# A change to a kernel

A Trainium2 kernel in Tile for eight cores. Each change is traced through the code before it is run; then its result is given, and at the end why.

## The inputs

From the reference program:

~~~python
D_MODEL = 1024
BATCH = 1
SEQ = 256
DEPTH = 2
CHUNK = 64
Q_BLOCK = 128
EPS = 1e-6
A_HEADS = 8
A_NOPE = 64
A_ROPE = 32
A_VDIM = 64
A_QLORA = 256
A_KVLORA = 128
ROPE_THETA = 10000.0
B_HEADS = 4
B_DIM = 64
POOL_WINDOWS = (2, 4, 8, 16)
POOL_CH = 64
A_WIDTH = A_HEADS * A_VDIM
B_WIDTH = B_HEADS * B_DIM
C_WIDTH = len(POOL_WINDOWS) * POOL_CH
D_MIX = A_WIDTH + B_WIDTH + C_WIDTH
A_IN = A_QLORA + A_KVLORA + A_ROPE
B_IN = 3 * B_WIDTH
D_IN = A_IN + B_IN + C_WIDTH
N_GROUPS = 4
EXPERTS_PER_GROUP = 8
TOP_K_INNER = 2
D_EXPERT = 256
kernel_name = 'hybrid_mla_stickbreak_pool_hmoe'
_drawn_inputs = setup_float32
def setup_float32(seed: int = 0) -> dict:
    key = jax.random.key(0)
    ks = jax.random.split(key, 20)
    L, D = DEPTH, D_MODEL
    def nrm(k, shape, fan_in):
        return jax.random.normal(k, shape, jnp.float32) * (fan_in ** -0.5)
    def gain(k, shape):
        return 1.0 + 0.02 * jax.random.normal(k, shape, jnp.float32)
    return {
        'x': jax.random.normal(ks[0], (BATCH, SEQ, D), jnp.float32),
        'norm1_g': gain(ks[1], (L, D)),
        'w_in': nrm(ks[2], (L, D, D_IN), D),
        'q_norm_g': gain(ks[3], (L, A_QLORA)),
        'w_uq': nrm(ks[4], (L, A_QLORA, A_HEADS * (A_NOPE + A_ROPE)), A_QLORA),
        'kv_norm_g': gain(ks[5], (L, A_KVLORA)),
        'w_ukv': nrm(ks[6], (L, A_KVLORA, A_HEADS * (A_NOPE + A_VDIM)), A_KVLORA),
        'pool_w': nrm(ks[7], (L, len(POOL_WINDOWS), POOL_CH, POOL_CH), POOL_CH),
        'pool_scale': gain(ks[8], (L, C_WIDTH)),
        'w_out': nrm(ks[9], (L, D_MIX, D), D_MIX),
        'norm2_g': gain(ks[10], (L, D)),
        'w_group': nrm(ks[11], (L, D, N_GROUPS), D),
        'b_group': 0.01 * jax.random.normal(ks[12], (L, N_GROUPS), jnp.float32),
        'w_expert': nrm(ks[13], (L, D, N_GROUPS * EXPERTS_PER_GROUP), D),
        'b_expert': 0.01 * jax.random.normal(ks[14], (L, N_GROUPS * EXPERTS_PER_GROUP), jnp.float32),
        'w_gate': nrm(ks[15], (L, N_GROUPS, EXPERTS_PER_GROUP, D, D_EXPERT), D),
        'w_up': nrm(ks[16], (L, N_GROUPS, EXPERTS_PER_GROUP, D, D_EXPERT), D),
        'w_down': nrm(ks[17], (L, N_GROUPS, EXPERTS_PER_GROUP, D_EXPERT, D), D_EXPERT),
        'final_g': gain(ks[18], (D,)),
    }
def setup_float32(seed=0):
    import zlib
    import numpy as np
    out = dict(_drawn_inputs(seed))
    spreads = {}
    factors = {'q_norm_g': 8.0, 'kv_norm_g': 2.823, 'b_group': 3.026, 'final_g': 8.481, 'b_expert': 3.218}
    for name, (base, spread) in spreads.items():
        noise = np.random.default_rng([zlib.crc32(name.encode()), seed]).standard_normal(out[name].shape)
        drawn = base * np.exp(spread * noise) if base else spread * noise
        out[name] = __import__('jax').numpy.asarray(drawn.astype(out[name].dtype))
    for name, factor in factors.items():
        out[name] = (out[name] * factor).astype(out[name].dtype)
    return out
def setup_inputs():
    return {k: jnp.asarray(v).astype(jnp.bfloat16) for k, v in setup_float32(0).items()}
~~~

## The kernel

This version passes the check below. Parts that the changes do not touch are left out, as marked.

~~~python
import numpy as np
import concourse.bass as bass
from concourse import mybir
BF = mybir.dt.bfloat16
F16 = mybir.dt.float16
F32 = mybir.dt.float32
U16 = mybir.dt.uint16
ALU = mybir.AluOpType
ACT = mybir.ActivationFunctionType
AX = mybir.AxisListType
ALLC = ("core_a", "core_b", "hbm")
# ... lines 12 to 17 stand in the diff
        "w_ukv": (None, None, ALLC),
        "w_out": (None, None, ALLC),
# ... lines 20 to 28 left out
for _n, _w in (("ident", 128), ("nident", 128), ("ident_big", 128), ("mneg", 128), ("lneg", 128), ("neg8", 128),
               ("utri", 128), ("ones", 128), ("iota1", 32)):
# ... lines 31 to 33 left out
def _consts():
    p = np.arange(128)[:, None]
    c = np.arange(128)[None, :]
    a = np.zeros((128, C16_W), np.float16)
    def put(n, v):
        a[:, C16[n][0]:C16[n][1]] = v
    put("ident", p == c)
    put("nident", -1.0 * (p == c))
    put("ident_big", BIG * (p == c))
# ... lines 43 to 51 stand in the diff
        t = np.arange(256)
        full = ((t[None, :] - t[:, None] >= 0) & (t[None, :] - t[:, None] < w)) / np.minimum(t + 1.0, w)[None, :]
        full = full - np.eye(256)
        wm[g, :, 0:256] = full[0:128]
        wm[g, :, 256:384] = full[128:256, 128:256]
    pos = np.arange(256, dtype=np.float32)
    inv = 10000.0 ** (-np.arange(0, 32, 2, dtype=np.float32) / 32)
    ang = inv[:, None] * pos[None, :]
    cos, sin = np.cos(ang), np.sin(ang)
# ... lines 61 to 67 stand in the diff
    mk[0, 0] = -BIG * (t < 64)
    mk[1, 0] = -BIG * ((t >= 128) & (t < 192))
    mk[0, 1] = BIG * ((t >= 64) & (t < 128))
    mk[1, 1] = BIG * (t >= 192)
    return a, es, wm, f32c, mk
def kernel(tc, ins, outs):
    nc = tc.nc
    a16, es_np, wm_np, f32_np, mk_np = _consts()
    cc_d = nc.inline_tensor(np.concatenate([a16.view(np.uint16), f32_np.view(np.uint16)], 1), name="cc")
    es_d = nc.inline_tensor(es_np, name="es")
# ... lines 78 to 80 left out
    idb_d = nc.inline_tensor(np.eye(128).astype(ml_dtypes.bfloat16), name="idb")
# ... lines 82 to 84 left out
    with tc.sbuf_pool(name="cst", bufs=1) as cp, tc.sbuf_pool(name="wk", bufs=1) as wk, tc.sbuf_pool(name="wp", bufs=6) as wp, \
# ... lines 86 to 89 left out
        def psB(shape=(128, 512), dt=F32):
            return ppb.tile(list(shape), dt, tag="psb", name="psb")
        x = ins["x"]
        xt = cp.tile([128, 2, 1024], BF, name="xt")
        xo = cp.tile([32, 1024], BF, name="xo")
        xsl = cp.tile([128, 2, 128], BF, name="xsl")
        idb = cp.tile([128, 128], BF, name="idb")
        cct = cp.tile([128, C16_W + 520], U16, name="cct")
        c16 = cct[:, 0:C16_W].bitcast(F16)
        cf = cct[:, C16_W:C16_W + 520].bitcast(F32)
        es = cp.tile([32, 1024], F16, name="es")
        rows1 = cp.tile([16, 128], BF, name="rows1")
        rows2 = cp.tile([32, 128], BF, name="rows2")
        rowsq = cp.tile([8, 128], BF, name="rowsq")
        wA = [cp.tile([128, 8, 672], BF, name=f"wA{l}") for l in range(2)]
        pid = nc.sync.partition_id()
        nc.scalar.dma_start(out=idb[:], in_=idb_d[:, :])
        nc.scalar.dma_start(out=rows1[:], in_=ins["norm1_g"].rearrange("l (k p) -> (l k) p", p=128))
        nc.sync.dma_start(out=xo[:], in_=x[0, bass.ds(nc.sync.snap(pid * 32), 32), :])
# ... lines 109 to 113 left out
        nc.scalar.preload_act_table_set("natural_log_exp_and_others")
        nc.scalar.dma_start(out=rowsq[0:4, :], in_=ins["q_norm_g"].rearrange("l (k p) -> (l k) p", p=128))
        nc.scalar.dma_start(out=rowsq[4:6, :], in_=ins["kv_norm_g"].rearrange("l (k p) -> (l k) p", p=128))
        warm = cp.tile([128, 512], BF, name="warm")
# ... lines 118 to 127 stand in the diff
        epst = {}
        for key, v in (("1", EPS), ("k", EPS * EPS), ("q", 96 * EPS * EPS), ("1024", 1024 * EPS)):
            epst[key] = cp.tile([128, 1], F32, name=f"eps{key}")
            nc.gpsimd.memset(epst[key][:], v)
        def keep_warm(n, after=None):
            pw_ = psB()
            for i in range(n):
# ... lines 135 to 140 stand in the diff
        wo = [cp.tile([128, 8, 128], BF, name=f"wo{l}") for l in range(2)]
        wr = [cp.tile([128, 36], BF, name=f"wr{l}") for l in range(2)]
        wrf = [cp.tile([128, 36], F32, name=f"wrf{l}") for l in range(2)]
        pw = [cp.tile([64, 32], BF, name=f"pw{l}") for l in range(2)]
        bias = cp.tile([128, 2, 36], BF, name="bias")
        wgu = [[None] * 4 for l in range(2)]
        wd = [cp.tile([128, 4, 2, 1024], BF, name=f"wd{l}") for l in range(2)]
        gbc = cp.tile([128, 128], BF, name="gbc")
        wmt = cp.tile([128, 384], F16, name="wmt")
        qk = [cp.tile([98, 2, 256], (F32, F16)[l], name=f"qk{l}") for l in range(2)]
# ... lines 151 to 157 left out
        def gate(n, behind):
            tc.add_manual_dep(bulk[n], behind.ins.name, SYNC, reason="bulk pacing behind an exchange")
        def load_attn(l):
# ... lines 161 to 164 left out
            for a, b in ((wA[l][:, :, 448:512], w[:, :, bass.ds(hb * 64 + 416, 64)]),
                         (wA[l][:, :, 512:576], w[:, :, bass.ds(hb * 64 + 672, 64)]),
                         (wA[l][:, :, 576:608], w[:, :, bass.ds(pid * 32 + 928, 32)]),
                         (wA[l][:, :, 608:672], w[:, :, bass.ds(hb * 64 + 1184, 64)])):
# ... lines 169 to 172 left out
        def load_small(l, eng):
            eng.dma_start(out=wuq[l][:, :, 0:96], in_=ins["w_uq"][l].rearrange("(k p) c -> p k c", p=128))
            eng.dma_start(out=wukv[l][:], in_=ins["w_ukv"][l])
        def swaps(l):
# ... lines 177 to 179 left out
            e.tensor_copy(wuq[l][:, :, 96:112], wuq[l][:, :, 80:96])
            e.tensor_copy(wuq[l][:, :, 112:128], wuq[l][:, :, 64:80])
        def load_small2(l, eng, eng2):
            nc.sync.dma_start(out=pw[l][:], in_=ins["pool_w"][l, bass.ds(hb, 1), :, bass.ds((pid % 2) * 32, 32)].rearrange("a c d -> (a c) d"))
# ... lines 184 to 187 left out
            eng2.dma_start(out=wr[l][:, 0:32], in_=ins["w_expert"][l])
            eng2.dma_start(out=wr[l][:, 32:36], in_=ins["w_group"][l])
# ... lines 190 to 210 left out
        nc.sync.dma_start(out=xsl[:], in_=x[0, :, bass.ds(nc.sync.snap(pid * 128), 128)].rearrange("(t p) d -> p t d", p=128))
        pq_(out=bias[:, :, 0:32], in_=ins["b_expert"][:, :].unsqueeze(0).broadcast_to([128, 2, 32]))
        pq_(out=bias[:, :, 32:36], in_=ins["b_group"][:, :].unsqueeze(0).broadcast_to([128, 2, 4]))
        pq_(out=es[:], in_=es_d[:, :])
# ... lines 215 to 219 left out
        nc.sync.dma_start(out=gbc[:], in_=ins["final_g"][bass.ds(nc.sync.snap(pid * 128), 128)].unsqueeze(0).broadcast_to([128, 128]))
        load_moe(1)
        def C(n, rows=128):
            return c16[0:rows, C16[n][0]:C16[n][1]]
        gp = ps((128, 1024), BF)
# ... lines 225 to 227 left out
        def act(o, i, f, **kw):
            return nc.scalar.activation(o, i, f, **kw)
        def rsq(o, i, key, scale=1.0, n=128):
            act(o, i, ACT.Ln, bias=epst[key][0:n, :], scale=scale)
            return act(o, o, ACT.Exp, scale=-0.5)
        xg = cp.tile([128, 8, 256], F16, name="xg0")
        x_all = cp.tile([128, 8, 2, 128], F16, name="x_all")
        nxt = cp.tile([128, 8, 256], F16, name="nxt")
        ssq_all = cp.tile([128, 8, 2], F32, name="ssq_all")
        PT = cp.tile([128, 8, 256], F16, name="PT")
        ssq = wk.tile([128, 2], F32, name="ssq")
        junk = PT[:, 0:4, :].rearrange("p r t -> p (r t)")
        def load_x(k2, e):
            tp = ps((128, 1024), BF)
            for t in range(2):
                for kk in range(2):
                    k = 2 * k2 + kk
                    nc.tensor.transpose(tp[:, kk * 256 + t * 128:kk * 256 + t * 128 + 128], xt[:, t, k * 128:(k + 1) * 128], idb[:])
            for kk in range(2):
                k = 2 * k2 + kk
                src = tp[:, kk * 256:kk * 256 + 256]
                if e == 0:
                    act(xg[:, k, :], src, ACT.Copy, scale=g1c[:, k:k + 1])
                else:
                    nc.vector.tensor_scalar_mul(xg[:, k, :], src, g1c[:, k:k + 1])
        def square_x(t):
            act(junk, xt[:, t, :], ACT.Square, accum_out=ssq[:, t:t + 1])
# ... lines 255 to 257 left out
        gsl = cp.tile([128, 4], F32, name="gsl")
        def prep_gains():
            gp2 = psB((128, 1024), BF)
            nc.tensor.transpose(gp2[:, 0:32], rows2[:], idb[0:32, 0:32])
# ... lines 262 to 272 stand in the diff
            nc.vector.tensor_scalar_mul(gcq[:, 0:4], gq_p[:, 0:4], 96 ** -0.5)
            nc.vector.tensor_copy(gcq[:, 4:6], gq_p[:, 4:6])
        xres = [cp.tile([128, 256], F32, name=f"xres{i}") for i in range(2)]
        xr16 = [cp.tile([128, 256], F16, name="xr16")] * 2
        every = cp.tile([128, 8, 256], F16, name="every")
        lg_all = cp.tile([128, 8, 74], F32, name="lg_all")
        rec = cp.tile([128, 8, 128], F16, name="rec")
        va = cp.tile([128, 2, 128], F16, name="va")
        lat = cp.tile([128, 8, 32], F16, name="lat")
        nc.gpsimd.memset(va[:], 1.0)
        nc.gpsimd.memset(lat[:], 0.0)
        def gather(dst, src, pat, how="repeat"):
            with tc.collective(replica_groups=G8, shared_outs=[dst], sems=1) as cc:
                (recv,) = cc.sems
# ... lines 287 to 295 stand in the diff
        for l in range(2):
# ... lines 297 to 314 stand in the diff
                i = 0
                for xx in parts:
                    for k in range(8):
                        nc.tensor.matmul(p[:, 0:256], wA[l][:, k, c0:c0 + 128], xx[:, k, :], start=(i == 0), stop=(i == n - 1))
                        i += 1
                return p
            qkl = qk[l]
            ch = wk.tile([128, 3, 256], F16, name="ch")
            sq = wk.tile([128, 3, 256], F16, name="sq")
            def latent(p, c):
                g = gcq[:, 4 + l:5 + l] if c == 2 else gcq[:, 2 * l + c:2 * l + c + 1]
                nc.vector.tensor_scalar_mul(ch[:, c, :], p[:, 0:256], g)
                act(sq[:, c, :], p[:, 0:256], ACT.Square, scale=0.25)
            one = (hi,)
            if l == 0:
                xoT = wk.tile([128, 8, 32], F32, name="xoT")
                xop = wk.tile([128, 2, 8, 32], F16, name="xop")
                sqo = wk.tile([128, 8, 32], BF, name="sqo")
                tpo = psB((128, 1024), BF)
                for k in range(8):
                    nc.tensor.transpose(tpo[:, k * 32:k * 32 + 32], xo[:, k * 128:k * 128 + 128], idb[0:32, 0:32])
                tpv = tpo[:, 0:256].rearrange("p (k t) -> p k t", k=8)
                nc.vector.tensor_tensor(xoT[:], tpv, g1c[:, 0:8].unsqueeze(2).broadcast_to([128, 8, 32]), ALU.mult)
# ... lines 338 to 343 stand in the diff
                r1 = wk.tile([128, 32], F32, name="r1")
                rsq(r1[:], px[:, 0:32], "1", scale=1.0 / 1024)
                cols = (256, 0, 128, 384)
                pl = psB()
                for h in range(2):
                    for j in range(4):
# ... lines 350 to 369 stand in the diff
                nc.vector.tensor_tensor(kr_t[:], ca[0:64, 3, :], cf[0:64, bass.ds(nc.vector.snap(pid_v * 32), 32)], ALU.mult)
                kr_f = wk.tile([32, 32], F32, name="kr_f")
                nc.vector.tensor_tensor(kr_f[:], kr_t[0:32, :], kr_t[32:64, :], ALU.add)
                nc.vector.tensor_copy(lat[0:32, 6, :], kr_f[:])
# ... lines 374 to 396 stand in the diff
                nc.tensor.matmul(z[:, 0:256], bqk[64:128, 1, 0:128], bqk[64:128, 0, 0:256], start=True, stop=False, skip_group_check=True)
                nc.tensor.matmul(z[:, 256:384], bqk[64:128, 1, 128:256], bqk[64:128, 0, 128:256], start=False, stop=False, skip_group_check=True)
                nc.tensor.matmul(z[:, 0:128], C("ident_big"), C("mneg"), start=False, stop=False, skip_group_check=True)
                nc.tensor.matmul(z[:, 256:384], C("ident_big"), C("mneg"), start=False, stop=True, skip_group_check=True)
            vu = wk.tile([128, 2, 96], F16, name="vu")
            def proj_vu():
                pvu = psB()
# ... lines 404 to 407 left out
                for t in range(2):
                    act(vu[:, t, :], pvu[:, t * 96:t * 96 + 96], ACT.Copy, scale=rt_tok[:, t:t + 1])
            csq = wk.tile([128, 256], F32, name="csq")
            if l == 0:
                p4 = proj(384, one)
                nc.vector.tensor_tensor(bqk[64:128, 0, :], p4[64:128, 0:256], rbc[64:128, :], ALU.mult)
                p5 = proj(512, one)
                nc.vector.tensor_tensor(bqk[64:128, 1, :], p5[0:64, 0:256], rbc[0:64, :], ALU.mult)
# ... lines 416 to 422 stand in the diff
                pv = ps()
                for t in range(2):
                    for e in range(4):
                        nc.tensor.matmul(pv[32 * e:32 * e + 32, t * 64:t * 64 + 64], la[:, 4 * t + e, 0, :], wukv[l][:, 64:128], start=True, stop=True,
                                         tile_position=(0, 32 * e))
                nc.vector.tensor_tensor(qkl[64:96, 1, :].rearrange("p (r t) -> p r t", r=8), la[0:32, :, 6, :], la[0:32, :, 7, :], ALU.add)
                nc.vector.tensor_tensor(csq[64:128, :], pq[64:128, 0:256], cf[64:128, 0:256], ALU.mult)
# ... lines 430 to 436 stand in the diff
                nc.tensor.matmul(pkb[0:64, 0:256], ec[:, 0, 0:64], dgef, start=False, stop=True)
                pk = psB()
# ... lines 439 to 450 stand in the diff
                nc.tensor.matmul(pqb[:, 0:256], ec[:, 1, :], dgef, start=False, stop=True)
                pq = ps()
                for c in range(2):
# ... lines 454 to 467 stand in the diff
            nc.tensor.matmul(sc[:, 128:384], qTl[:, 128:256], kTl[:, 0:256], start=True, stop=True)
# ... lines 469 to 474 stand in the diff
            az = wk.tile([128, 384], F16, name="az")
            act(ez[:], z[:, 0:384], ACT.Exp, scale=0.125)
            nc.vector.tensor_scalar_min(ez[:], ez[:], float(2.0 ** 60))
            act(lz[:], ez[:], ACT.Ln, bias=1.0)
            mx = wk.tile([128, 2], F32, name="mx")
            dgm = wk.tile([128, 2, 128], BF, name="dgm")
            for t in range(2):
                a, b = ((0, 128), (128, 384))[t]
                nc.vector.tensor_reduce(mx[:, t:t + 1], sc[:, a:b], AX.X, ALU.max)
                nc.vector.tensor_scalar_mul(dgm[:, t, :], C("nident"), mx[:, t:t + 1])
# ... lines 485 to 488 left out
            else:
                pv = ps()
                for t in range(2):
                    nc.tensor.matmul(pv[:, 128 + t:129 + t], sq[:, 2, t * 128:t * 128 + 128], C("ones")[:, 0:1], start=True, stop=False)
# ... lines 493 to 495 left out
                rsq(rk[:], pv[:, 128:130], "k", scale=0.125)
# ... lines 497 to 499 left out
            nc.tensor.matmul(sT[:, 0:256], onesbb[:], dgmf, start=False, stop=False, skip_group_check=True)
            nc.tensor.matmul(sT[:, 256:384], onesbb[:], dgmf[:, 128:256], start=False, stop=True, skip_group_check=True)
            pT = wk.tile([128, 384], F16, name="pT")
            act(pT[:], sT[:, 0:384], ACT.Exp)
            nc.vector.scalar_tensor_tensor(sp[:], z[:, 0:384], 0.125, lz[:], ALU.mult, ALU.max)
            nc.tensor.matmul(z[:, 0:256], C("lneg"), sp[:, 0:256], start=False, stop=False, skip_group_check=True)
            nc.tensor.matmul(z[:, 256:384], C("lneg"), sp[:, 256:384], start=False, stop=False, skip_group_check=True)
            nc.tensor.matmul(z[:, 128:256], C("neg8"), sp[:, 256:384], start=False, stop=True, skip_group_check=True)
            act(az[:], z[:, 0:384], ACT.Exp, scale=0.125)
            pd = psB()
            nc.tensor.matmul(pd[0:64, 0:256], vu[:, 0, 32:96], wmt[:, 0:256], start=True, stop=False)
            nc.tensor.matmul(pd[0:64, 128:256], vu[:, 1, 32:96], wmt[:, 256:384], start=False, stop=True)
            dT = wk.tile([64, 256], F16, name="dT")
            nc.vector.tensor_copy(dT[:], pd[0:64, 0:256])
            mixed = wk.tile([128, 256], F16, name="mixed")
# ... lines 515 to 519 left out
            pyc = psB()
            nc.tensor.matmul(pyc[0:32, 0:256], pw[l][:], dT[:], start=True, stop=True)
# ... lines 522 to 528 stand in the diff
            nc.vector.tensor_tensor(mixed[0:64, :], pya[0:64, 0:256], den[:], ALU.mult)
            nc.vector.tensor_scalar_mul(mixed[96:128, :], pyc[0:32, 0:256], gcol[0:32, R_PS + l:R_PS + l + 1])
            nc.vector.tensor_copy(mixed[64:96, :], pyb[0:32, 0:256])
            gather(every[:], mixed[:], "R p f -> S p R f")
            if l == 0:
                tpx = ps((128, 1024), BF)
# ... lines 535 to 538 left out
            prep_late(l)
            pT2 = ps()
# ... lines 541 to 547 stand in the diff
            act(sqx[:], xn[:], ACT.Square)
            plg = ps()
            for t in range(2):
                nc.tensor.matmul(plg[:, t * 37:t * 37 + 36], xn[:, t * 128:t * 128 + 128], wrf[l][:], start=True, stop=True)
            for t in range(2):
                nc.tensor.matmul(plg[:, t * 37 + 36:t * 37 + 37], sqx[:, t * 128:t * 128 + 128], onesb, start=True, stop=True)
# ... lines 554 to 556 left out
            pK = psB()
            for t in range(2):
# ... lines 559 to 565 stand in the diff
            ls = wk.tile([128, 2, 37], F32, name="ls")
# ... lines 567 to 613 stand in the diff
                for rr in range(4):
                    r = h * 4 + rr
                    for t in range(2):
# ... lines 617 to 670 stand in the diff
            hT = wk.tile([128, 2, 128], F16, name="hT")
            nc.vector.tensor_copy(hT[:].rearrange("p f s -> p (f s)"), ph[:, 0:256])
            ysl = wk.tile([128, 8, 128], F16, name="ysl")
            for hh in range(2):
                py = ps()
                for f in range(2):
                    for e in range(4):
                        last_dn = nc.tensor.matmul(py[32 * e:32 * e + 32, :], hT[:, f, 32 * e:32 * e + 32], wd[l][:, e, f, hh * 512:hh * 512 + 512],
                                         start=(f == 0), stop=(f == 1), tile_position=(0, 32 * e))
                dst = ysl[:, hh * 4:hh * 4 + 4, :].rearrange("p r d -> p (r d)")
                if hh == 0:
                    nc.vector.tensor_copy(dst, py[:])
                else:
# ... lines 684 to 691 stand in the diff
            s2 = wk.tile([128, 2], F32, name="s2")
            pxx = ps()
            if l == 0:
# ... lines 695 to 701 stand in the diff
                sqy = wk.tile([128, 256], BF, name="sqy")
                act(sqy[:], xm[:], ACT.Square)
                pq2 = ps()
                for t in range(2):
                    nc.tensor.matmul(pq2[:, t:t + 1], sqy[:, t * 128:t * 128 + 128], onesb, start=True, stop=True)
# ... lines 707 to 709 left out
            else:
                for t in range(2):
                    for r in range(8):
                        nc.tensor.matmul(pxx[:, t * 128:t * 128 + 128], PT[:, r, t * 128:t * 128 + 128], rec[:, r, :], start=(r == 0), stop=(r == 7))
                xf = wk.tile([128, 256], F32, name="xf")
                for t in range(2):
                    tsl = slice(t * 128, t * 128 + 128)
                    nc.vector.tensor_tensor(xf[:, tsl], pxx[:, tsl], xk[:, t, :], ALU.add)
                    nc.vector.tensor_tensor(pay[:, tsl], xf[:, tsl], gbc[:], ALU.mult)
                    act(junk[:, 0:128], xf[:, tsl], ACT.Square, accum_out=s2[:, t:t + 1])
            with tc.collective(replica_groups=G8, shared_outs=[nxt[:], ssq_all[:]], sems=2) as cc:
                c1, c2 = cc.sems
                i1 = cc.remote_dma_broadcast_einops(nxt[:], pay[:], remote_sem=c1, repeat="R p f -> S p R f")
                i2 = cc.remote_dma_broadcast_einops(ssq_all[:], s2[:], remote_sem=c2, repeat="R p f -> S p R f")
# ... lines 724 to 734 stand in the diff
        ob = xt
# ... lines 736 to 743 stand in the diff
~~~

## The check

Each version is built for the chip and then run in the instruction-level simulator with its race detector on. The run must end, and the outputs must be finite and agree with the reference within bounds. A version can fail by a data race, a semaphore race, a deadlock, NaN or inf, wrong values, a read of memory that it has not written, or a refusal by the build. The simulator fills memory that was never written with NaN and refuses most reads of bytes that still belong to an earlier tile. Tile gives a tile its slot at its first write; tiles of one tag take their slots in the order in which the code first writes them, while other ready work may be reordered; a deadlock over slots is found when the kernel is built.

## Change 1, to the kernel above

~~~diff
--- before.py
+++ after.py
@@ -12,6 +12,8 @@
 G8 = [list(range(8))]
 EPS = 1e-6
 BIG = 60000.0
+PB = 1024.0
+GB = 2.0 ** 60
 def input_shard_spec():
     return {
         "w_uq": (None, None, ALLC),
@@ -43,9 +45,9 @@
     put("mneg", -BIG * (p >= c))
     put("lneg", -8.0 * (p >= c))
     put("neg8", -8.0)
-    put("utri", p <= c)
+    put("utri", (p <= c) + PB * (p == c))
     put("ones", 1.0)
-    put("iota1", np.arange(1, 33)[None, :])
+    put("iota1", np.arange(1, 33)[None, :] + PB)
     es = ((np.arange(1024)[None, :] // 32) == np.arange(32)[:, None]).astype(np.float16)
     wm = np.zeros((4, 128, 384), np.float16)
     for g, w in enumerate((2, 4, 8, 16)):
@@ -61,7 +63,7 @@
     cs64 = np.concatenate([cos, cos, -sin, sin], 0)
     cs = np.concatenate([cs64, cs64], 0).astype(np.float32)
     slot = np.zeros((128, 4), np.float32)
-    slot[:, 0] = np.arange(128) % 32 + 1
+    slot[:, 0] = np.arange(128) % 32 + 1 + PB
     f32c = np.concatenate([cs, slot], 1).astype(np.float32)
     mk = np.zeros((2, 2, 256), np.float32)
     t = np.arange(256)
@@ -118,10 +120,13 @@
         nc.vector.memset(warm[:], 0.0)
         onesf = cp.tile([128, 128], F32, name="onesf")
         ec = cp.tile([128, 2, 128], BF, name="ec")
+        onesbb = cp.tile([128, 128], BF, name="onesbb")
+        onesb = onesbb[:, 0:1]
+        nc.vector.memset(onesbb[:], 1.0)
         nc.vector.memset(onesf[:], 1.0)
-        inv1 = cp.tile([128, 2, 128], F32, name="inv1")
-        nc.gpsimd.memset(inv1[:, 0], 1.0 / 128)
-        nc.gpsimd.memset(inv1[:, 1], 1.0 / 256)
+        inv1 = cp.tile([128, 2, 128], F16, name="inv1")
+        nc.vector.memset(inv1[:, 0], 1.0 / 128)
+        nc.vector.memset(inv1[:, 1], 1.0 / 256)
         nc.gpsimd.memset(ec[:, 0], EPS * 8 / 1024)
         nc.gpsimd.memset(ec[:, 1], EPS * 16 / 1024)
         nc.gpsimd.memset(rows2[:], 0.0)
@@ -135,6 +140,7 @@
                 m = nc.tensor.matmul(pw_[:], warm[:, 0:128], warm[:], start=True, stop=True)
         keep_warm(7)
         pid_v = nc.vector.partition_id()
+        pid_g = nc.gpsimd.partition_id()
         hb = nc.sync.snap(pid // 2)
         wuq = [cp.tile([128, 2, 128], BF, name=f"wuq{l}") for l in range(2)]
         wukv = [cp.tile([128, 128], BF, name=f"wukv{l}") for l in range(2)]
@@ -262,11 +268,13 @@
             nc.vector.tensor_copy(gcol[:], gp2[:, 0:32])
         def prep_late(l):
             if l == 0:
+                nc.vector.tensor_scalar_mul(bias[:, :, 32:36], bias[:, :, 32:36], GB)
                 nc.vector.tensor_scalar_mul(g2x[:], gcol[:, R_G2:R_G2 + 16], 32.0)
                 nc.vector.tensor_copy(gsl[:, 0:1], g1c[:, bass.ds(pid_v + 8, 1)])
                 nc.vector.tensor_copy(gsl[:, 1:2], gcol[:, bass.ds(pid_v + R_G2, 1)])
                 nc.vector.tensor_copy(gsl[:, 2:3], gcol[:, bass.ds(pid_v + (R_G2 + 8), 1)])
-            nc.vector.tensor_scalar(wrf[l][:], wr[l][:], gsl[:, 1 + l:2 + l], 32.0, ALU.mult, ALU.mult)
+            nc.vector.tensor_scalar(wrf[l][:, 0:32], wr[l][:, 0:32], gsl[:, 1 + l:2 + l], 32.0, ALU.mult, ALU.mult)
+            nc.vector.tensor_scalar(wrf[l][:, 32:36], wr[l][:, 32:36], gsl[:, 1 + l:2 + l], 32.0 * GB, ALU.mult, ALU.mult)
         def prep_gq():
             gq_p = psB((128, 1024), BF)
             nc.tensor.transpose(gq_p[:, 0:6], rowsq[0:6, :], idb[0:6, 0:6])
@@ -287,9 +295,6 @@
                 inc = cc.remote_dma_broadcast_einops(dst, src, remote_sem=recv, **{how: pat})
                 cc.wait_inc(recv, inc, acquire=[dst])
         ones1 = onesf[:, 0:1]
-        onesbb = cp.tile([128, 128], BF, name="onesbb")
-        onesb = onesbb[:, 0:1]
-        nc.gpsimd.memset(onesbb[:], 1.0)
         hi = xg
         lat_all = x_all[:].rearrange("p r t d -> p r (t d)")
         xcur = xres[0]
@@ -297,18 +302,22 @@
             dg = wk.tile([128, 2, 128], F32, name="dg")
             dge = wk.tile([128, 2, 128], BF, name="dge")
             dgef = dge[:].rearrange("p t c -> p (t c)")
+            pr_ = psB()
             rbc = wk.tile([128, 256], F32, name="rbc")
             rt_tok = wk.tile([128, 2], F32, name="rt_tok")
             csr = wk.tile([64, 256], F32, name="csr")
-            def norms():
+            def norms1():
                 for t in range(2):
                     nc.vector.tensor_scalar_mul(dg[:, t, :], idb[:], ssq[:, t:t + 1])
                 nc.gpsimd.tensor_copy(dge[:], dg[:])
-                pr_ = psB()
                 nc.tensor.matmul(pr_[:, 0:256], onesf[:], dg[:].rearrange("p t c -> p (t c)"), start=True, stop=True)
+            def norms2():
                 rsq(rbc[:], pr_[:, 0:256], "1", scale=1.0 / 1024)
                 nc.gpsimd.tensor_tensor(csr[:], cf[0:64, 0:256], rbc[0:64, :], ALU.mult)
                 rsq(rt_tok[:], ssq[:], "1", scale=1.0 / 1024)
+            def norms():
+                norms1()
+                norms2()
             def proj(c0, parts, p=None):
                 p = ps() if p is None else p
                 n = 8 * len(parts)
@@ -338,6 +347,7 @@
                 act(sqo[:], tpv, ACT.Square)
                 nc.vector.tensor_copy(xop[:, 0], xoT[:])
                 nc.vector.tensor_tensor(xop[:, 1], xoT[:], xop[:, 0], ALU.subtract)
+                keep_warm(3)
                 px = psB()
                 for k in range(8):
                     nc.tensor.matmul(px[:, 0:32], onesbb[:], sqo[:, k, :], start=(k == 0), stop=(k == 7))
@@ -350,20 +360,24 @@
                         for k in range(4 * h, 4 * h + 4):
                             nc.tensor.matmul(pl[:, j * 64:j * 64 + 64], wA[l][:, k, cols[j]:cols[j] + 128], xop[:, :, k, :],
                                              start=(j == 0 and k == 0), stop=(k == 7), skip_group_check=True)
+                keep_warm(2)
                 square_x(0)
+                square_x(1)
                 prep_gq()
                 plv = pl[:, 0:256].rearrange("p (j h t) -> p j h t", j=4, h=2)
                 ca = wk.tile([128, 4, 32], F32, name="ca")
-                cb = wk.tile([128, 4, 32], F32, name="cb")
-                nc.vector.tensor_copy(ca[:], plv[:, :, 0, :])
-                nc.vector.tensor_tensor(ca[:], plv[:, :, 1, :], ca[:], ALU.add)
-                nc.vector.tensor_tensor(ca[:], ca[:], r1[:].unsqueeze(1).broadcast_to([128, 4, 32]), ALU.mult)
+                cb = wk.tile([128, 4, 32], F16, name="cb")
+                cc1 = wk.tile([128, 4, 32], F32, name="cc1")
+                r1b = r1[:].unsqueeze(1).broadcast_to([128, 4, 32])
+                nc.vector.tensor_tensor(ca[:], plv[:, :, 0, :], r1b, ALU.mult)
+                nc.vector.tensor_tensor(cc1[:], plv[:, :, 1, :], r1b, ALU.mult)
+                nc.vector.tensor_tensor(ca[:], ca[:], cc1[:], ALU.add)
                 nc.vector.tensor_tensor(cb[:], ca[:], ca[:], ALU.mult)
-                load_x(0, 0)
                 pr2 = psB()
                 nc.tensor.matmul(pr2[:, 0:32], inv1[:, 0], cb[:, 0, :], start=True, stop=True)
                 for c in range(2):
                     nc.tensor.matmul(pr2[:, 32:96], inv1[:, 1], cb[:, 1 + c:2 + c, :].broadcast_to([128, 2, 32]), start=(c == 0), stop=(c == 1))
+                load_x(0, 0)
                 nc.vector.tensor_tensor(ca[:, 1:3, :], ca[:, 1:3, :], gcq[:, 0:2].unsqueeze(2).broadcast_to([128, 2, 32]), ALU.mult)
                 nc.vector.tensor_scalar_mul(ca[:, 0, :], ca[:, 0, :], gcq[:, 4:5])
                 kr_t = wk.tile([64, 32], F32, name="kr_t")
@@ -374,23 +388,18 @@
                 nc.vector.tensor_tensor(lat[0:32, 7, :], kr_f[:], lat[0:32, 6, :], ALU.subtract)
                 r2 = wk.tile([128, 3, 32], F32, name="r2")
                 rsq(r2[:].rearrange("p j t -> p (j t)"), pr2[:, 0:96], "1")
-                nc.vector.tensor_tensor(ca[:, 0:3, :], ca[:, 0:3, :], r2[:], ALU.mult)
-                nc.vector.tensor_copy(lat[:, 0:3, :], ca[:, 0:3, :])
-                nc.vector.tensor_tensor(lat[:, 3:6, :], ca[:, 0:3, :], lat[:, 0:3, :], ALU.subtract)
+                nc.vector.tensor_tensor(lat[:, 0:3, :], ca[:, 0:3, :], r2[:], ALU.mult)
+                nc.vector.tensor_tensor(cc1[:, 0:3, :], ca[:, 0:3, :], r2[:], ALU.mult)
+                nc.vector.tensor_tensor(lat[:, 3:6, :], cc1[:, 0:3, :], lat[:, 0:3, :], ALU.subtract)
                 gather(lat_all, lat[:].rearrange("p j t -> p (j t)"), "R p f -> S p R f")
                 load_x(1, 0)
                 load_x(2, 1)
                 load_x(3, 1)
-                square_x(1)
                 norms()
             else:
-                p = proj(256, one)
-                norms()
-                latent(p, 2)
-                p = proj(0, one)
-                latent(p, 0)
-                p = proj(128, one)
-                latent(p, 1)
+                latent(proj(256, one), 2)
+                latent(proj(0, one), 0)
+                norms1()
             bqk = wk.tile([128, 2, 256], F16, name="bqk")
             z = psB()
             def stick_scores():
@@ -416,7 +425,8 @@
                 la = lat_all.rearrange("p r (j t) -> p r j t", j=8)
                 pq = ps()
                 for i, (c, j) in enumerate(((0, 1), (1, 2), (0, 4), (1, 5))):
-                    nc.tensor.matmul(pq[:, 0:256], wuq[l][:, c, :], la[:, :, j, :], start=(i == 0), stop=(i == 3))
+                    m = nc.tensor.matmul(pq[:, 0:256], wuq[l][:, c, :], la[:, :, j, :], start=(i == 0), stop=(i == 3))
+                gate(0, m)
                 pk = ps()
                 for j in range(2):
                     nc.tensor.matmul(pk[0:64, 0:256], wukv[l][:, 0:64], la[:, :, 3 * j, :], start=(j == 0), stop=(j == 1))
@@ -430,7 +440,6 @@
                 nc.scalar.copy(qkl[0:64, 1, :], pk[0:64, 0:256])
                 nc.vector.tensor_tensor(qkl[64:96, 0, :], csq[64:96, :], csq[96:128, :], ALU.add)
                 nc.scalar.copy(qkl[0:64, 0, :], pq[0:64, 0:256])
-                stick_scores()
             else:
                 pkb = ps()
                 nc.tensor.matmul(pkb[0:64, 0:256], C("ones")[:, 0:64], sq[:, 2, :], start=True, stop=False)
@@ -439,12 +448,8 @@
                 nc.tensor.matmul(pk[0:64, 0:256], wukv[l][:, 0:64], ch[:, 2, :], start=True, stop=True)
                 rkb = wk.tile([64, 256], F32, name="rkb")
                 rsq(rkb[:], pkb[0:64, 0:256], "k", scale=0.125, n=64)
+                latent(proj(128, one), 1)
                 nc.vector.tensor_tensor(qkl[0:64, 1, :], pk[0:64, 0:256], rkb[:], ALU.mult)
-                p4 = proj(384, one)
-                tmpk = wk.tile([64, 256], F32, name="tmpk")
-                nc.vector.tensor_tensor(bqk[64:128, 0, :], p4[64:128, 0:256], rbc[64:128, :], ALU.mult)
-                nc.vector.tensor_tensor(tmpk[:], p4[0:64, 0:256], csr[:], ALU.mult)
-                nc.vector.tensor_tensor(qkl[64:96, 1, :], tmpk[0:32, :], tmpk[32:64, :], ALU.add)
                 pqb = ps()
                 for c in range(2):
                     nc.tensor.matmul(pqb[:, 0:256], C("ones"), sq[:, c, :], start=(c == 0), stop=False)
@@ -454,14 +459,19 @@
                     nc.tensor.matmul(pq[:, 0:256], wuq[l][:, c, :], ch[:, c, :], start=(c == 0), stop=(c == 1))
                 rqb = wk.tile([128, 256], F32, name="rqb")
                 rsq(rqb[:], pqb[:, 0:256], "k", scale=0.0625)
+                norms2()
                 tmpq = wk.tile([128, 256], F32, name="tmpq")
                 nc.vector.tensor_tensor(csq[64:128, :], cf[64:128, 0:256], pq[64:128, 0:256], ALU.mult)
+                nc.vector.tensor_tensor(tmpq[64:128, :], csq[64:128, :], rqb[64:128, :], ALU.mult)
                 nc.vector.tensor_tensor(qkl[0:64, 0, :], pq[0:64, 0:256], rqb[0:64, :], ALU.mult)
-                nc.vector.tensor_tensor(tmpq[64:128, :], csq[64:128, :], rqb[64:128, :], ALU.mult)
                 nc.vector.tensor_tensor(qkl[64:96, 0, :], tmpq[64:96, :], tmpq[96:128, :], ALU.add)
+                p4 = proj(384, one)
+                tmpk = wk.tile([64, 256], F32, name="tmpk")
+                nc.vector.tensor_tensor(tmpk[:], p4[0:64, 0:256], csr[:], ALU.mult)
+                nc.vector.tensor_tensor(bqk[64:128, 0, :], p4[64:128, 0:256], rbc[64:128, :], ALU.mult)
+                nc.vector.tensor_tensor(qkl[64:96, 1, :], tmpk[0:32, :], tmpk[32:64, :], ALU.add)
                 p5 = proj(512, one, psB())
                 nc.vector.tensor_tensor(bqk[64:128, 1, :], p5[0:64, 0:256], rbc[0:64, :], ALU.mult)
-                stick_scores()
             qTl, kTl = qkl[:, 0, :], qkl[:, 1, :]
             sc = ps()
             nc.tensor.matmul(sc[:, 0:128], qTl[:, 0:128], kTl[:, 0:128], start=True, stop=True)
@@ -469,6 +479,7 @@
             sT = ps()
             nc.tensor.matmul(sT[:, 0:256], kTl[:, 0:128], qTl[:, 0:256], start=True, stop=False, skip_group_check=True)
             nc.tensor.matmul(sT[:, 256:384], kTl[:, 128:256], qTl[:, 128:256], start=False, stop=False, skip_group_check=True)
+            stick_scores()
             ez = wk.tile([128, 384], F32, name="ez")
             lz = wk.tile([128, 384], F32, name="lz")
             sp = wk.tile([128, 384], F16, name="sp")
@@ -522,7 +533,7 @@
             pyb = psB()
             nc.tensor.matmul(pyb[0:32, 0:256], vu[:, 0, 0:32], az[:, 0:256], start=True, stop=False)
             last = nc.tensor.matmul(pyb[0:32, 128:256], vu[:, 1, 0:32], az[:, 256:384], start=False, stop=True)
-            keep_warm(8, last)
+            keep_warm(5)
             den = wk.tile([64, 256], F32, name="den")
             act(den[:], pya[64:128, 0:256], ACT.Ln)
             act(den[:], den[:], ACT.Exp, scale=-1.0)
@@ -541,7 +552,7 @@
             for r in range(8):
                 m = nc.tensor.matmul(pT2[:, 0:256], wo[l][:, r, :], every[:, r, :], start=(r == 0), stop=(r == 7))
                 if r == 0 and l == 0:
-                    gate(16, m)
+                    gate(14, m)
             xn = xres[1]
             nc.vector.tensor_tensor(xn[:], pT2[:, 0:256], xcur[:], ALU.add)
             sqx = wk.tile([128, 256], BF, name="sqx")
@@ -559,7 +570,7 @@
                 for r in range(8):
                     nc.tensor.matmul(pK[:, t * 128:t * 128 + 128], every[:, r, t * 128:t * 128 + 128], wo[l][:, r, :], start=(r == 0), stop=False)
                 last = nc.tensor.matmul(pK[:, t * 128:t * 128 + 128], xr16[l][:, t * 128:t * 128 + 128], C("ident"), start=False, stop=True)
-            keep_warm(14, last)
+            keep_warm(10)
             xk = wk.tile([128, 2, 128], F16, name="xk")
             nc.scalar.copy(xk[:].rearrange("p t d -> p (t d)"), pK[:, 0:256])
             gather(x_all[:].rearrange("p r t d -> p r (t d)"), xk[:].rearrange("p t d -> p (t d)"), "R p f -> S p R f")
@@ -567,47 +578,59 @@
             rt = wk.tile([128, 2], F32, name="rt")
             m = nc.vector.tensor_reduce(rt[:], lg_all[:, :, 36:74:37].rearrange("p r c -> p c r"), AX.X, ALU.add)
             if l == 0:
-                gate(20, m)
+                gate(18, m)
             rsq(rt[:], rt[:], "1024")
             nc.vector.tensor_reduce(ls[:].rearrange("p t c -> p (t c)"), lg_all[:].rearrange("p r c -> p c r"), AX.X, ALU.add)
             lg = wk.tile([128, 2, 36], F32, name="lg")
             gm = wk.tile([128, 2], F32, name="gm")
-            pen = wk.tile([128, 2, 4], F32, name="pen")
             elm = wk.tile([128, 2, 32], F32, name="elm")
             top = wk.tile([128, 2, 8], F32, name="top")
+            sel = wk.tile([128, 2, 32], F16, name="sel")
             for t in range(2):
                 nc.vector.scalar_tensor_tensor(lg[:, t, :], ls[:, t, 0:36], rt[:, t:t + 1], bias[:, l, :], ALU.mult, ALU.add)
-            nc.vector.tensor_reduce(gm[:], lg[:, :, 32:36], AX.X, ALU.max)
-            for t in range(2):
-                nc.vector.tensor_scalar(pen[:, t, :], lg[:, t, 32:36], gm[:, t:t + 1], -1e30, ALU.is_lt, ALU.mult)
-            nc.vector.tensor_tensor(elm[:].rearrange("p t (g e) -> p t g e", g=4), lg[:, :, 0:32].rearrange("p t (g e) -> p t g e", g=4),
-                                    pen[:].unsqueeze(3).broadcast_to([128, 2, 4, 8]), ALU.add)
+            for t in range(2):
+                nc.vector.tensor_reduce(gm[:, t:t + 1], lg[:, t, 32:36], AX.X, ALU.max)
+            for t in range(2):
+                nc.vector.scalar_tensor_tensor(elm[:, t, :].rearrange("p (g e) -> p g e", g=4), lg[:, t, 32:36].unsqueeze(2).broadcast_to([128, 4, 8]),
+                                               gm[:, t:t + 1], lg[:, t, 0:32].rearrange("p (g e) -> p g e", g=4), ALU.subtract, ALU.add)
             for t in range(2):
                 nc.vector.max(top[:, t, :], elm[:, t, :])
-            sel = wk.tile([128, 2, 32], F16, name="sel")
-            nc.vector.tensor_tensor(sel[:], elm[:], top[:, :, 1:2].broadcast_to([128, 2, 32]), ALU.is_ge)
+            for t in range(2):
+                nc.vector.tensor_scalar(sel[:, t, :], elm[:, t, :], top[:, t, 1:2], None, ALU.is_ge)
             pc = ps()
             nc.tensor.matmul(pc[:, 0:32], C("utri"), sel[:, 0, :], start=True, stop=True)
             nc.tensor.matmul(pc[:, 32:64], C("utri"), sel[:, 1, :], start=True, stop=False)
             nc.tensor.matmul(pc[:, 32:64], C("ones"), sel[:, 0, :], start=False, stop=True)
-            pos = wk.tile([128, 2, 32], F16, name="pos")
-            nc.vector.tensor_tensor(pos[:], pc[:, 0:64].rearrange("p (t e) -> p t e", t=2), sel[:], ALU.mult)
             P = wk.tile([128, 2, 4, 32], F16, name="P")
             for t in range(2):
-                nc.vector.tensor_tensor(P[:, t], pos[:, t, bass.ds(pid_v * 4, 4)].unsqueeze(2).broadcast_to([128, 4, 32]),
+                nc.vector.tensor_tensor(P[:, t], pc[:, bass.ds(nc.vector.snap(pid_v * 4 + 32 * t), 4)].unsqueeze(2).broadcast_to([128, 4, 32]),
                                         C("iota1").unsqueeze(1).broadcast_to([128, 4, 32]), ALU.is_equal)
             negm = wk.tile([128, 2, 2], F32, name="negm")
-            nc.vector.tensor_scalar_mul(negm[:, :, 0], top[:, :, 0], -1.0)
-            nc.vector.tensor_scalar_mul(negm[:, :, 1], gm[:], -1.0)
+            act(negm[:, :, 1], gm[:], ACT.Copy, scale=-1.0 / GB)
+            act(negm[:, :, 0], top[:, :, 0], ACT.Copy, scale=-1.0)
             ee = wk.tile([128, 2, 32], F32, name="ee")
             e2 = wk.tile([128, 2], F32, name="e2")
             ge = wk.tile([128, 2, 4], F32, name="ge")
             gs = wk.tile([128, 2], F32, name="gs")
             for t in range(2):
-                act(ge[:, t, :], lg[:, t, 32:36], ACT.Exp, bias=negm[:, t, 1:2], accum_out=gs[:, t:t + 1])
+                act(ge[:, t, :], lg[:, t, 32:36], ACT.Exp, bias=negm[:, t, 1:2], scale=1.0 / GB, accum_out=gs[:, t:t + 1])
+            for t in range(2):
+                act(e2[:, t:t + 1], top[:, t, 1:2], ACT.Exp, bias=negm[:, t, 0:1])
+            for t in range(2):
                 act(ee[:, t, :], elm[:, t, :], ACT.Exp, bias=negm[:, t, 0:1])
-                last_exp = act(e2[:, t:t + 1], top[:, t, 1:2], ACT.Exp, bias=negm[:, t, 0:1])
-            tl = nc.scalar.preload_act_table_set("silu_and_others")
+            pos = wk.tile([128, 2, 32], F16, name="pos")
+            act(pos[:], pc[:, 0:64].rearrange("p (t e) -> p t e", t=2), ACT.Copy)
+            nc.scalar.preload_act_table_set("silu_and_others")
+            wsum = wk.tile([128, 2], F32, name="wsum")
+            cmb = wk.tile([128, 2, 32], F32, name="cmb")
+            slr = wk.tile([128, 2, 6], BF, name="slr")
+            gp_ = nc.gpsimd
+            gp_.tensor_copy(slr[:, :, 0], rt[:])
+            gp_.tensor_tensor(slr[:, :, 1], rt[:], slr[:, :, 0], ALU.subtract)
+            gp_.tensor_scalar_add(wsum[:], e2[:], 1.0)
+            gp_.tensor_tensor(wsum[:], wsum[:], gs[:], ALU.mult)
+            gp_.tensor_tensor(cmb[:], ee[:], sel[:], ALU.mult)
+            gp_.tensor_tensor(slr[:, :, 2:6], cmb[:, :, bass.ds(gp_.snap(pid_g * 4), 4)], wsum[:].unsqueeze(2).broadcast_to([128, 2, 4]), ALU.divide)
             ts = wk.tile([128, 8, 128], F16, name="ts")
             for h in range(2):
                 pg = ps()
@@ -617,54 +640,39 @@
                         nc.tensor.matmul(pg[:, rr * 128:rr * 128 + 128], x_all[:, r, t, :], P[:, t].rearrange("p e s -> p (e s)"),
                                          start=(t == 0), stop=(t == 1))
                 gs4 = g2x[:, l * 8 + h * 4:l * 8 + h * 4 + 4]
-                if h == 0:
-                    nc.vector.tensor_tensor(ts[:, 0:4, :], pg[:].rearrange("p (r s) -> p r s", r=4),
-                                            gs4.unsqueeze(2).broadcast_to([128, 4, 128]), ALU.mult)
-                else:
-                    for rr in range(4):
-                        act(ts[:, 4 + rr, :], pg[:, rr * 128:rr * 128 + 128], ACT.Copy, scale=gs4[:, rr:rr + 1])
-            wsum = wk.tile([128, 2], F32, name="wsum")
-            nc.vector.scalar_tensor_tensor(wsum[:], e2[:], 1.0, gs[:], ALU.add, ALU.mult)
-            nc.vector.reciprocal(wsum[:], wsum[:])
-            cmb = wk.tile([128, 2, 32], F32, name="cmb")
-            for t in range(2):
-                nc.vector.scalar_tensor_tensor(cmb[:, t, :], ee[:, t, :], wsum[:, t:t + 1], sel[:, t, :], ALU.mult, ALU.mult)
-            slr = wk.tile([128, 2, 6], BF, name="slr")
-            for t in range(2):
-                nc.vector.tensor_copy(slr[:, t, 2:6], cmb[:, t, bass.ds(pid_v * 4, 4)])
-            nc.vector.tensor_copy(slr[:, :, 0], rt[:])
-            nc.vector.tensor_tensor(slr[:, :, 1], rt[:], slr[:, :, 0], ALU.subtract)
-            psl = psB()
-            for t in range(2):
-                nc.tensor.matmul(psl[:, 0:6], P[:, t].rearrange("p e s -> p (e s)"), slr[:, t, :], start=(t == 0), stop=(t == 1))
+                nc.vector.tensor_tensor(ts[:, h * 4:h * 4 + 4, :], pg[:].rearrange("p (r s) -> p r s", r=4),
+                                        gs4.unsqueeze(2).broadcast_to([128, 4, 128]), ALU.mult)
+            pp2 = psB((128, 1024), F16)
+            for t in range(2):
+                nc.tensor.transpose(pp2[0:32, t * 128:t * 128 + 128], pos[:, t, :], C("ident"))
+            posT = wk.tile([32, 256], F16, name="posT")
+            act(posT[:], pp2[0:32, 0:256], ACT.Copy)
+            def scat(r2):
+                pb = psB()
+                for rr in range(2):
+                    r = 2 * r2 + rr
+                    nc.tensor.matmul(pb[:, rr * 256:rr * 256 + 256], es[:, r * 128:r * 128 + 128], posT[:], start=True, stop=True)
+                nc.vector.tensor_scalar(PT[:, 2 * r2:2 * r2 + 2, :].rearrange("p r t -> p (r t)"), pb[:], cf[:, 256:257], None, ALU.is_equal)
+            scat(0)
             pgu = ps()
             for k in range(8):
                 for e in range(4):
                     last_gu = nc.tensor.matmul(pgu[32 * e:32 * e + 32, :], ts[:, k, 32 * e:32 * e + 32], wgu[l][e][:, k, :], start=(k == 0), stop=(k == 7),
                                      tile_position=(0, 32 * e))
+            psl = psB()
+            for t in range(2):
+                nc.tensor.matmul(psl[:, 0:6], P[:, t].rearrange("p e s -> p (e s)"), slr[:, t, :], start=(t == 0), stop=(t == 1))
             rslot = wk.tile([128, 2], F32, name="rslot")
             nc.vector.tensor_copy(rslot[:, 1:2], psl[:, 0:1])
             nc.vector.tensor_tensor(rslot[:, 0:1], rslot[:, 1:2], psl[:, 1:2], ALU.add)
+            sil = wk.tile([128, 256], F32, name="sil")
+            act(sil[:], pgu[:, 0:256], ACT.Silu, scale=rslot[:, 0:1])
+            nc.scalar.preload_act_table_set("natural_log_exp_and_others")
             cslot = wk.tile([128, 1], F32, name="cslot")
             for e in range(4):
                 nc.vector.tensor_tensor(cslot[32 * e:32 * e + 32, :], rslot[32 * e:32 * e + 32, 0:1], psl[32 * e:32 * e + 32, 2 + e:3 + e], ALU.mult)
-            pp2 = psB((128, 1024), F16)
-            for t in range(2):
-                tt = nc.tensor.transpose(pp2[0:32, t * 128:t * 128 + 128], pos[:, t, :], C("ident"))
-            posT = wk.tile([32, 256], F16, name="posT")
-            nc.vector.tensor_copy(posT[:], pp2[0:32, 0:256])
-            sil = wk.tile([128, 256], F32, name="sil")
-            si = act(sil[:], pgu[:, 0:256], ACT.Silu, scale=rslot[:, 0:1])
-            tl = nc.scalar.preload_act_table_set("natural_log_exp_and_others")
             hid = wk.tile([128, 256], F16, name="hid")
             nc.vector.scalar_tensor_tensor(hid[:], pgu[:, 256:512], cslot[:], sil[:], ALU.mult, ALU.mult)
-            def scat(r2, after=None):
-                pb = psB()
-                for rr in range(2):
-                    r = 2 * r2 + rr
-                    mm = nc.tensor.matmul(pb[:, rr * 256:rr * 256 + 256], es[:, r * 128:r * 128 + 128], posT[:], start=True, stop=True)
-                nc.vector.tensor_scalar(PT[:, 2 * r2:2 * r2 + 2, :].rearrange("p r t -> p (r t)"), pb[:], cf[:, 256:257], None, ALU.is_equal)
-            scat(0)
             ph = ps((128, 1024), F16)
             for f in range(2):
                 nc.tensor.transpose(ph[:, f * 128:f * 128 + 128], hid[:, f * 128:f * 128 + 128], C("ident"))
@@ -684,8 +692,8 @@
                     nc.scalar.copy(dst, py[:])
             gather(rec[:], ysl[:], "R p S f -> S p R f", how="rearrange")
             for r2 in range(1, 4):
-                scat(r2, last_dn)
-            keep_warm(4, last_dn)
+                scat(r2)
+            keep_warm(3)
             if l == 0:
                 swaps(1)
             pay = wk.tile([128, 256], F16, name="pay")
@@ -695,7 +703,7 @@
                 for r in range(8):
                     m = nc.tensor.matmul(pxx[:, 0:256], rec[:, r, :], PT[:, r, :], start=(r == 0), stop=(r == 7))
                     if r == 0:
-                        gate(38, m)
+                        gate(33, m)
                 xm = xres[0]
                 nc.vector.tensor_tensor(xm[:], pxx[:, 0:256], xn[:], ALU.add)
                 nc.vector.tensor_scalar_mul(pay[:], xm[:], gsl[:, 0:1])
@@ -724,11 +732,11 @@
                 cc.wait_inc(c1, i1, acquire=[nxt[:]])
                 cc.wait_inc(c2, i2, acquire=[ssq_all[:]])
             if l == 0:
-                keep_warm(7)
+                keep_warm(4)
             ssq = wk.tile([128, 2], F32, name="ssq")
             m = nc.vector.tensor_reduce(ssq[:], ssq_all[:].rearrange("p r t -> p t r"), AX.X, ALU.add)
             if l == 0:
-                gate(41, m)
+                gate(36, m)
             hi = nxt[:]
         rf = wk.tile([128, 2], F32, name="rf")
         rsq(rf[:], ssq[:], "1", scale=1.0 / 1024)
@@ -736,8 +744,5 @@
         for t in range(2):
             src = nxt[:, :, t * 128:t * 128 + 128]
             dst = ob[:, t, :].rearrange("p (r d) -> p r d", r=8)
-            if t == 0:
-                nc.vector.tensor_scalar_mul(dst, src, rf[:, t:t + 1])
-            else:
-                act(dst, src, ACT.Copy, scale=rf[:, t:t + 1])
+            nc.vector.tensor_scalar_mul(dst, src, rf[:, t:t + 1])
             (nc.sync, nc.scalar)[t].dma_start(out=out[0, t * 128:t * 128 + 128, :], in_=ob[:, t, :])
~~~

### Trace

**Step 1. Hunks in order.**
- Constants: `PB` and `GB` are new. `utri`, `iota1` and `slot` are biased by 1024.
- Setup: `onesbb` is created earlier. `inv1` becomes F16, and VectorE does these memsets. `pid_g` is new.
- `prep_late`: group columns of `wrf` and `bias` are scaled by 2^60.
- `norms` is split into `norms1` and `norms2`; `pr_` (tag psb) is created at the top of the loop.
- Layer 0: more `keep_warm`, `square_x(1)` earlier, new `cc1`, F16 `cb`, rewritten `lat`.
- Layer 1: `latent`, `norms2`, `p4` and `p5` are reordered; `stick_scores` now follows `sT`.
- Gate indices 16/20/38/41 become 14/18/33/36, and `gate(0, m)` is new.
- Routing: `pen` is gone, `P` reads `pc` in PSUM, `pos` is an ACT copy, and the combine weights move to GpSimd.
- Expert part: `ts` goes wholly to VectorE; `scat(0)` and `psl` are reordered.
- Output: VectorE scales both halves.

**Step 2. Do biased positions still match?** `pc[c,e]` is the sum over p of `utri[p,c]*sel[p,e]`. A selected token gets 1024 plus its inclusive count; an unselected one gets the bare count.
- For t=0, the first selected token gives 1025 and the last possible gives 1152.
- For t=1, `C("ones")` adds the count of `sel[:, 0]`, so the maximum is 1280.
- An unselected token gives at most 256, below 1025, so it matches no slot. That replaces the old product with `sel`.

F16 holds every integer to 2048, so 1025 on the diagonal, `iota1` = 1025..1056 and `pos` are exact. `scat` selects a row of `posT` through the one-hot `es` and compares with `cf[:, 256:257]`, which is `slot` = 1025..1056. All three sites carry the same offset.

**Step 3. Is the `P` operand legal?** `pc[:, bass.ds(nc.vector.snap(pid_v * 4 + 32 * t), 4)]`: core 0 at t=0 reads columns 0..3, core 3 at t=0 reads 12..15, and core 7 at t=1 reads 60..63. Columns 0..63 are written by the three matmuls. One input is PSUM and the other, `C("iota1")`, is SBUF, within the Trainium skill's PSUM-page limit of one PSUM tensor input. ACT also reads `pc` for `pos`; Tile serializes two engines on one bank. The second `start=True` on columns 32:64 clears bits only, and columns 0:32 are already complete.

**Step 4. Can the 2^60 scale break the group choice?** `wrf[l][:, 32:36]` is multiplied by `32.0 * GB` = 2^65 in F32. Logits become about 2^60 to 2^63, far below the F32 limit. `lg_all`, `ls` and `lg` are F32. The copy from `plg` into the payload stands in left-out lines 554 to 556, so its tile is not visible.

`bias[:, :, 32:36]` is BF16, and a power of two is exact there. It is scaled once, under `l == 0`, for both layers. `prep_late(0)` stands before the first `lg`, and the scaling reads bytes loaded by the `pq_` lines. Column 36 is not scaled, so `rt` is untouched.

`elm` is `(group - gm) + expert`. The winning group gives exactly 0 plus the expert logit, since subtraction comes first. A losing group with a difference of 1e-6 gives about -1e12, so it stays below all eight winning experts. An exact tie behaves as with `is_lt`. The shapes are [128,4,8] on both inputs and the output.

**Step 5. Do the exponentials stay finite?** `negm[:, :, 1]` is `gm * -2^-60`, and `ge` uses `scale=1.0 / GB`, so its argument is at most 0. `ee` has arguments down to about -1e18, giving 0, and at most 0 at the top. `e2` takes `top[:, t, 1:2]`, which lies in the winning group because that group has eight members. `gs` is at least 1. No overflow or division by zero arises.

**Step 6. The GpSimd chain.** Operands are `rt`, `e2`, `gs`, `ee`, `sel`, `wsum`, `cmb` and `slr`, all SBUF wk tiles, so the ban on GpSimd PSUM access is kept. The weight is `ee*sel/((e2+1)*gs)`, as before. Core 7 slices columns 28..31 of 32. Columns 0, 1 and 2:6 of `slr` are all written before `psl` reads 0:6. Each core reads its own partitions, and Tile adds the waits. Whether `ALU.divide` is accepted on this engine the Trainium skill does not say; this stays a residual risk.

**Step 7. Layer 0 latents.** `ca` and `cc1` each read one PSUM view of `plv` times `r1b`; their sum is the old value. `cb` in F16 holds squares of order 1 to a few tens, and rounding averages out over 128 or 256 terms; 1/128 and 1/256 are exact in F16. `cb` and `inv1` are now both F16. `lat[:, 3:6]` is `cc1 - lat[:, 0:3]`, with `cc1` overwritten after its use in `ca`. `lat[:, 0:3]` is the rounded product, so the pair still sums to it. `onesbb` is written before `px` uses it.

`square_x(1)` reuses `junk` after `square_x(0)` on the same engine; `PT` has no reader yet. `ssq` has both columns before `norms()`.

**Step 8. Layer 1 order: is anything read before it is written?** `dgef` comes from `norms1`, before `pkb` and `pqb`. `ch[:, 2]` and `sq[:, 2]` precede `pk` and `pkb`; `latent(proj(128, one), 1)` precedes the `pqb` loop over c=0,1. `rqb` needs no `rbc`. `norms2` gives `csr` and `rbc` before `tmpk` and both `bqk` writes. `stick_scores` follows these in both layers, and `ez` follows it. `sT` stays open while `z` is written, but they are separate tiles and therefore separate banks. `rt_tok` is used in `proj_vu`; its call is left out, but no printed line between `norms1` and `norms2` calls it.

**Step 9. Can PSUM slots deadlock?** `pr_` takes its slot at the `norms1` matmul, not at `psB()`. In layer 1 it is held across `pk`, whose readers `rkb` and the `qkl` product need no later psb tile. `norms2` then frees `pr_`, before `p5` and `z`. In layer 0 the added `keep_warm` tiles have no readers and end with their matmuls, while the readers of `pl` take only `r1` and `pl` itself as operands. In the expert part, `pp2`, `pb` and `psl` are each read by lines needing no later psb tile. The slot counts are in left-out lines, but no printed chain closes a cycle.

**Step 10. Gates.** `gate(0, m)` makes `bulk[0]` wait for the layer 0 `pq` matmul. A cycle needs `pq` to depend on `bulk[0]` or on something queued after it. `pq` reads `wuq[l]`, loaded in `load_small` through `eng.dma_start`, and the gathered latents. The contents of `bulk` stand in left-out lines, so neither this nor indices 14, 18, 33 and 36 can be followed. All the new indices are below 41, so they exist.

**Step 11. Remaining places.** `silu_and_others` is preloaded after the exponentials; `posT` is a Copy, which every set contains. Names dropped (`last_exp`, `tl`, `si`, `tt`) have no printed later use, and `last_dn` remains assigned. `scat` is defined before its first call, and its later calls pass only `r2`. `ts` for h=1 has the shape that h=0 already had. The final VectorE scale covers both halves of `ob`. Space is nearly flat: `cc1` adds 512 bytes, `inv1` loses 512, `cb` loses 256 and `pen` goes.

**Step 12. Weighing.** No printed line yields a fault. The riskiest new access is the direct `pc` compare without the mask; it is closed by `put("utri", (p <= c) + PB * (p == c))` with `iota1` and `slot` carrying the same `PB`. Residual risks are the unseen `bulk` order behind `gate(0, m)`, then `ALU.divide` on GpSimd. The forecast is a pass.

Verdict before the run: it passes the check (chance of passing: 80 in 100).

### Result

The version was refused by the build.

~~~text
AssertionError: tensor_tensor on nc.gpsimd: divide with in0 dt.float32, in1 dt.float32 and out dt.bfloat16 has no Pool-engine datapath: with a floating-point out the Pool engine runs only pow, or add, subtract and mult on floating-point inputs (neuron-cc: NCC_IBIR766 "the Pool engine only supports pow/add/subtract/mult for float TensorTensor", or NCC_IXCG966 / NCC_IXCG083 when in0 is a 32- or 64-bit integer); use nc.vector.tensor_tensor
~~~

## Trying a fix

The message refuses a Pool tensor_tensor with divide, in0 and in1 float32 and out bfloat16. One printed line fits: the changed `gp_.tensor_tensor(slr[:, :, 2:6], ...)`, where `cmb` and `wsum` are F32, `slr` is BF and the operator is `ALU.divide`. Step 6 left that operator open as a risk. With a floating-point output the Pool engine runs pow, or add, subtract and mult on floating-point inputs. If this step is to stay on GpSimd, the repair must supply the quotient `ee*sel/((e2+1)*gs)` through an operator Pool has. A VectorE `reciprocal` of `wsum`, as the line before the change did, turns the quotient into a Pool mult. It covers two values per partition, so the rest of the chain stays on GpSimd. No other printed Pool line divides: they copy, add, subtract or multiply floats.

~~~diff
--- before.py
+++ after.py
@@ -630,6 +630,7 @@
             gp_.tensor_scalar_add(wsum[:], e2[:], 1.0)
             gp_.tensor_tensor(wsum[:], wsum[:], gs[:], ALU.mult)
+            nc.vector.reciprocal(wsum[:], wsum[:])
             gp_.tensor_tensor(cmb[:], ee[:], sel[:], ALU.mult)
-            gp_.tensor_tensor(slr[:, :, 2:6], cmb[:, :, bass.ds(gp_.snap(pid_g * 4), 4)], wsum[:].unsqueeze(2).broadcast_to([128, 2, 4]), ALU.divide)
+            gp_.tensor_tensor(slr[:, :, 2:6], cmb[:, :, bass.ds(gp_.snap(pid_g * 4), 4)], wsum[:].unsqueeze(2).broadcast_to([128, 2, 4]), ALU.mult)
             ts = wk.tile([128, 8, 128], F16, name="ts")
             for h in range(2):
~~~

Mult on float inputs is in the list of Pool operators that the message gives, so the refusal goes. `wsum` is at least 1, so its reciprocal is finite, and the value before the BF rounding differs only by F32 rounding. No tile is added; VectorE waits for Pool and Pool for VectorE over `wsum`, which Tile orders without a cycle. What remains is a fault that the early refusal hid, most likely in the gates on unprinted `bulk` entries. Chance of passing: 82 in 100.

The patched version passed the check.

The run confirms that Pool's divide was what the build refused; the patched version passes in the simulator and was not run on a chip. The patch cures the fault for the check. It gives up keeping the whole weight chain on GpSimd: the reciprocal is back on VectorE, with a wait each way. "they copy, add, subtract or multiply floats" leaves out the printed Pool memsets; they do not divide either.

## Why change 1 failed

The deciding rule comes from the message: what the Pool engine accepts in a `tensor_tensor` depends on the operator together with the dtypes, and divide with a floating-point output is outside it. Shapes, slices and memory play no part. Before the change, `nc.vector.reciprocal(wsum[:], wsum[:])` and the multiplications that followed ran on VectorE, so Pool was never asked to divide.

On a chip. The build refuses this version, so no program exists and nothing reaches a chip.

The trace in hindsight. Step 6 reached the line and stopped. It checked the memory, the slice of columns 28..31 and the written columns of `slr`, then left the acceptance of `ALU.divide` on this engine as a residual risk. Step 12 ranked that risk below the unseen order behind `gate(0, m)` and forecast a pass; the patched version keeps that gate and passes.

Step 6 named the right question and left it open; the false statement that decides the forecast is step 12's "No printed line yields a fault", since the printed divide line does. The printed code held a hint, not a proof: the removed lines took a `reciprocal` and multiplied, and the one printed `nc.gpsimd.tensor_tensor` of the earlier kernel is a multiplication. `ALU.divide` stands nowhere else in the printed code, on any engine, and here it stands in a line whose engine had changed. The list of allowed operations is printed only in the message.

One smaller slip, without effect on the result: step 9 names `rkb` as a reader of `pk`, but `rkb` reads `pkb`, which comes from `ps()`; the printed reader of `pk` is the `qkl` product.

To carry over. When a change puts a `tensor_tensor` on GpSimd, newly written or moved from VectorE, check its ALU operation and dtypes against what Pool accepts: with a floating-point output that is pow, or add, subtract and mult on floating-point inputs, so divide is refused.
